# A change to a kernel

A Trainium2 kernel in raw Bass. Each change is traced through the code before it is run; then its result is given, and at the end why.

## The inputs

From the reference program:

~~~python
D_MODEL = 1024
BATCH = 1
SEQ = 256
DEPTH = 2
GRID_W = 64
CTX_LEN = 256
HEAD_DIM = 64
MIX_WIDTH = 1024
N_MOD = 9
FFN_HIDDEN = 2816
NORM_EPS = 1e-6
FOURIER_GROUPS = 4
FOURIER_WIDTH = FOURIER_GROUPS * HEAD_DIM
GLA_HEADS = 6
GLA_DK = 64
GLA_DV = 128
GLA_GATE_RANK = 16
GLA_TAU = 16.0
GLA_CHUNK = 64
CONV_GROUPS = 4
CONV_WIDTH = CONV_GROUPS * HEAD_DIM
CONV_TAPS = 3
DIFF_HEADS = 6
DIFF_DV = 2 * HEAD_DIM
Q_BLOCK = 128
ROPE_THETA = 10000.0
ROPE_AXIS_DIM = HEAD_DIM // 2
N_EVEN = (DEPTH + 1) // 2
N_ODD = DEPTH // 2
EVEN_SPLITS = (FOURIER_WIDTH, GLA_HEADS * GLA_DK, GLA_HEADS * GLA_DK, GLA_HEADS * GLA_DV, GLA_HEADS * GLA_DV, GLA_GATE_RANK, GLA_GATE_RANK)
EVEN_IN = sum(EVEN_SPLITS)
ODD_SPLITS = (CONV_WIDTH, CONV_WIDTH, CONV_WIDTH, DIFF_HEADS * 2 * HEAD_DIM, DIFF_HEADS * 2 * HEAD_DIM, DIFF_HEADS * DIFF_DV)
ODD_IN = sum(ODD_SPLITS)
N_MIXERS = 2
RET_QK_DIM = 256
RET_HEADS = D_MODEL // RET_QK_DIM
RET_V_DIM = 2 * RET_QK_DIM
RET_CHUNK = 128
def setup_inputs(seed=0):
    out = dict(first_inputs(seed))
    for name, value in second_inputs(seed + 1).items():
        if name != "x":
            out[name + "_2"] = value
    return out
def setup_inputs(seed=0):
    import zlib
    import numpy as np
    out = dict(_drawn_inputs(seed))
    spreads = {}
    factors = {'ada_b': 2.928,
     'norm_ffn1': 4.454,
     'norm_ffn2': 4.954,
     'gla_gate_b': 6.765,
     'gla_norm': 5.666,
     'conv_b': 187.438,
     'lambda_q1': 8.0,
     'lambda_k1': 8.0,
     'lambda_q2': 3.47,
     'diff_norm': 25.463,
     'rel_bias_2': 5.267}
    for name, (base, spread) in spreads.items():
        noise = np.random.default_rng([zlib.crc32(name.encode()), seed]).standard_normal(out[name].shape)
        drawn = base * np.exp(spread * noise) if base else spread * noise
        out[name] = jnp.asarray(drawn.astype(out[name].dtype))
    for name, factor in factors.items():
        out[name] = (out[name] * factor).astype(out[name].dtype)
    return out
~~~

## The kernel

This version passes the check below. Parts that the changes do not touch are left out, as marked.

~~~python
import math
from contextlib import ExitStack
import numpy as np
import concourse.bass as bass
from concourse import mybir
P = 128
F32 = mybir.dt.float32
F32R = mybir.dt.float32r
ALU = mybir.AluOpType
ACT = mybir.ActivationFunctionType
AX = mybir.AxisListType.X
D = 1024
KC = D // P
T = 256
TB = T // P
# ... lines 16 to 19 left out
EPS_LN = 1e-5
MODS = 9
GLA_HEADS, GLA_DK, GLA_DV, GLA_CHUNK, GLA_TAU = 6, 64, 128, 64, 16.0
# ... lines 23 to 26 left out
ATT_HEADS, ATT_GROUPS = 16, 3
# ... lines 28 to 47 left out
        self.name, self.sem, self.step, self.value, self.at = name, sem, step, 0, {}
# ... lines 49 to 51 left out
    def then_inc(self, signal, *events):
        signal.value += signal.step
        for event in events:
            assert self.ins is None or signal.at[event] == signal.value, (signal.name, event)
            assert self.ins is not None or event not in signal.at, (signal.name, event)
            signal.at[event] = signal.value
        if self.ins is not None:
            self.ins.then_inc(signal.sem, signal.step)
class Engine:
# ... lines 61 to 65 left out
    def wait_ge(self, signal, event):
        if self.eng is None:
            return
        n = signal.at[event]
        if n > self.waited.get(signal.name, 0):
            self.eng.wait_ge(signal.sem, n)
            self.waited[signal.name] = n
    def matmul(self, out, lhsT, rhs, start, stop, loose=False):
        return Issued(self.eng and self.eng.matmul(out, lhsT, rhs, start=start, stop=stop, skip_group_check=loose))
    def transpose(self, out, in_):
        return Issued(self.eng and self.eng.transpose(out, in_, self.k.ident[:, :]))
    def activation(self, out, in_, func, scale=1.0, bias=0.0, accum=None):
        if accum is None:
            return Issued(self.eng and self.eng.activation(out, in_, func, bias=bias, scale=scale))
        return Issued(self.eng and self.eng.activation(out, in_, func, bias=bias, scale=scale, accum_out=accum))
    def tensor_tensor(self, out, a, b, op):
        return Issued(self.eng and self.eng.tensor_tensor(out, a, b, op))
    def tensor_scalar(self, out, a, s1, op0, s2=None, op1=None):
        if s2 is None:
            return Issued(self.eng and self.eng.tensor_scalar(out, a, s1, None, op0))
        return Issued(self.eng and self.eng.tensor_scalar(out, a, s1, s2, op0, op1))
    def scalar_tensor_tensor(self, out, a, s, b, op0, op1):
        return Issued(self.eng and self.eng.scalar_tensor_tensor(out, a, s, b, op0, op1))
    def running_sum(self, out, keep, a):
        return Issued(self.eng and self.eng.tensor_tensor_scan(out, keep, a, 0.0, ALU.mult, ALU.add))
    def reciprocal(self, out, a):
        return Issued(self.eng and self.eng.reciprocal(out, a))
# ... lines 93 to 100 left out
    def bank(self, name, signal, event, hold=False, of=None):
        if of is not None:
            b = of[self.turns.get(of, 0) % len(of)]
            self.turns[of] = self.turns.get(of, 0) + 1
        else:
            while self.turn in self.holds:
                self.turn = (self.turn + 1) % 8
            b = self.turn
            self.turn = (b + 1) % 8
        if hold:
            self.holds.add(b)
        if b in self.used:
            self.wait_ge(*self.used[b])
        self.used[b] = (signal, event)
        self.k.bank_at[name] = b
        return self.k.psum[b]
# ... lines 117 to 120 left out
        self.tag, self.hi, self.lo = tag, hi, lo
class Unit:
    pass
class Kernel:
    def small(self, name, a=0, b=None):
        s, e = SMALL_AT[name]
        return self.small_t[:, s + a:(e if b is None else s + b)]
    def mod(self, layer, part):
        at = (layer * MODS + part) * KC
        return self.mod_t[:, at:at + KC, :]
    def place(self, name, at, shape, dtype=F32):
# ... lines 132 to 135 left out
    def out_of(self, name):
        return self.psum[self.bank_at[name]]
# ... lines 138 to 141 left out
def take(e, name, w, k0, kn, c0, cn, split=True, book=False, summed=False):
# ... lines 143 to 146 left out
        u.name, u.index, u.kn, u.cn, u.split, u.summed = name, len(k.stream), kn, cn, split, summed
# ... lines 148 to 204 left out
def project(e, u, c, x, n, bank, ks=range(KC), k0=0, start=True, stop=True):
    for kk in ks:
# ... lines 207 to 221 left out
    for kk in order[1:]:
        if kk in aside:
# ... lines 224 to 233 left out
    for kk in range(KC):
# ... lines 235 to 240 left out
        bank = e.bank(names[q], *taken[q])
# ... lines 242 to 247 left out
SUM_HALVES = [(part, h) for f in ("a0", "b0", "a1") for part in SUM_PARTS[f] for h in range(2)]
# ... lines 249 to 252 left out
    at = FOLDED.index(part)
# ... lines 254 to 262 left out
    layer, at = divmod(part, MODS)
    u = take(e, ("ada", part, c), k.io["ada_w"][layer], 0, KC, at * D + c * 256, 256, split=False)
    e.wait_ge(k.scalar, "cs")
    bank = e.bank(("ada", part), k.scalar, ("ada", part), hold=True) if c == 0 else k.out_of(("ada", part))
    for kk in range(KC):
        g = kk % 4
        mm = e.matmul(bank[32 * g:32 * g + 32, 0:256], k.cs[:, kk, 6 - 2 * c:38 - 2 * c], u.raw[:, kk, :], c == 0 and kk < 4,
                      c == 3 and kk >= 4, loose=True)
# ... lines 271 to 285 left out
    bank = e.bank(("fold", part), k.vector, ("mod", part))
# ... lines 287 to 289 left out
        mm = e.matmul(bank[:, 8 * j:8 * j + 8], k.ada_rows[:, rows_buffer(part), j * P:(j + 1) * P], k.fold[:, :], True, True)
# ... lines 291 to 320 left out
def dve_mod(e, part):
    k = e.k
    at = part * KC
    e.wait_ge(k.product, ("fold", part))
    e.wait_ge(k.load("small"), "small")
    bias = k.small("ada_b", at, at + KC).rearrange("p (c j o) -> p j c o", j=2, o=1).broadcast_to([P, 2, 4, 2])
    e.tensor_tensor(k.mod_t[:, at:at + KC, :].rearrange("p (c j) r -> p j c r", j=2),
                    k.out_of(("fold", part))[:, 0:16].rearrange("p (j c r) -> p j c r", j=2, c=4), bias,
                    ALU.add).then_inc(k.vector, ("mod", part))
# ... lines 330 to 342 left out
    layer, at = divmod(part, MODS)
    return take(e, ("sum", part, h, kh), e.k.io["ada_w"][layer], 4 * kh, 4, at * D + h * 512, 512, split=False,
                book=True, summed=True)
def pe_sums(e, f):
# ... lines 347 to 350 left out
    for part, h in sums_done(f, b, 1):
        acc = k.sums[SUM_HALVES.index((part, h)) % 2]
        bank = e.bank(("ada", part), k.scalar, ("ada", part), hold=True) if h == 0 else k.out_of(("ada", part))
        e.wait_ge(k.vector, ("sum", part, h, 1))
        e.wait_ge(k.pooled, "one")
        for i in range(4 * h, 4 * h + 4):
            g, at = i % 4, i // 2 % 2 * 256
            mm = e.matmul(bank[32 * g:32 * g + 32, 0:256], k.sel[:, 7 - i:39 - i], acc[:, i % 2, at:at + 256], h == 0, h == 1,
                          loose=True)
# ... lines 360 to 369 left out
def dve_sums(e, f):
# ... lines 371 to 374 left out
    for n in sum_units(f, b):
        part, h, kh = SUM_PARTS[f][n // 4], n // 2 % 2, n % 2
        u, turn = sum_unit(e, f, n), SUM_HALVES.index((part, h))
        acc = k.sums[turn % 2]
# ... lines 379 to 383 left out
        for kk in range(4):
# ... lines 385 to 418 left out
def act_square(e, nid, kk, n, done):
    k = e.k
    if done is not None:
        e.wait_ge(k.vector, done)
    if kk == 0:
        if nid:
            e.wait_ge(k.product, ("stat", nid - 1))
        e.activation(k.acc[:, 0:n], k.hT[:, 0, 0:n], ACT.Square).then_inc(k.scalar, ("square", nid, 0))
        return
    if kk >= 3:
        e.wait_ge(k.pooled, ("sum", nid, kk - 2))
    e.activation(k.sq[:, kk % 2, 0:n], k.hT[:, kk, 0:n], ACT.Square).then_inc(k.scalar, ("square", nid, kk))
def pool_square_sum(e, nid, n):
    k = e.k
    for kk in range(1, KC - 1):
        e.wait_ge(k.scalar, ("square", nid, kk))
        if kk > 1:
            e.wait_ge(k.pooled, ("sum", nid, kk - 1))
        e.tensor_tensor(k.acc[:, 0:n], k.acc[:, 0:n], k.sq[:, kk % 2, 0:n], ALU.add).then_inc(k.pooled, ("sum", nid, kk))
def pe_rows(e, ncol, outs):
    k = e.k
    for c in range(ncol):
        e.wait_ge(k.vector, ("diag", e.diags))
        e.matmul(outs[c], k.ones[:, :], k.diag[:, e.diags % 4, :], True, True).then_inc(k.product, ("row", e.diags))
        e.diags += 1
def act_std(e, name, ncol, width, eps, stat, done):
    k = e.k
# ... lines 446 to 455 stand in the diff
            e.wait_ge(k.product, ("row", e.diags - 4))
        e.tensor_scalar(k.diag[:, e.diags % 4, :], k.ident[:, :], k.rs2[:, c:c + 1], ALU.mult).then_inc(
            k.vector, ("diag", e.diags))
        e.diags += 1
def pe_keep_busy(e, n):
    k = e.k
    bank = e.bank("spare", None, None)
    del e.used[k.bank_at["spare"]]
    for _ in range(n):
        e.matmul(bank[:, 0:P], k.ident[:, :], k.ones[:, :], True, True)
def pe_rms_rows(e, nid, n, taken):
    k = e.k
    stat = e.bank(("stat", nid), k.scalar, ("std", nid))
    if nid in NORM_STEPS:
        pe_ada_one(e)
    else:
        pe_keep_busy(e, 5)
    e.wait_ge(k.pooled, ("sum", nid, KC - 2))
    for tb in range(n // P):
        e.matmul(stat[:, tb:tb + 1], k.acc[:, tb * P:(tb + 1) * P], k.ones[:, 0:1], tb == 0, False, loose=True)
    e.wait_ge(k.scalar, ("square", nid, KC - 1))
    for tb in range(n // P):
        mm = e.matmul(stat[:, tb:tb + 1], k.sq[:, (KC - 1) % 2, tb * P:(tb + 1) * P], k.ones[:, 0:1], False, True, loose=True)
    mm.then_inc(k.product, ("stat", nid))
# ... lines 480 to 483 left out
    rows = e.bank(("rows", nid), *taken, hold=True)
# ... lines 485 to 487 left out
        take(e, name, w, 0, KC, c0, 256, book=True)
# ... lines 489 to 496 left out
def act_prenorm(e, nid, n, layer, part, first):
# ... lines 498 to 501 left out
    for kk in range(KC):
        for c in range(n // T):
            cs = slice(c * T, (c + 1) * T)
            e.wait_ge(k.vector, ("scaled", nid, kk, c))
# ... lines 506 to 513 left out
def dve_prenorm(e, nid, n, layer, part, gain, first):
# ... lines 515 to 521 left out
    e.scalar_tensor_tensor(k.coef[:, :, :], k.mod(layer, part + 1), 1.0, g, ALU.add, ALU.mult).then_inc(
        k.vector, ("coef", nid))
    e.wait_ge(k.vector, ("coef", nid))
    e.wait_ge(k.product, ("row", e.diags - 1))
    rows = k.out_of(("rows", nid))
    def scaled(kk):
        if kk >= 2:
            e.wait_ge(k.scalar, (("x", nid), "hi", kk - 2))
            e.wait_ge(k.vector, (("x", nid), "lo", kk - 2))
        for c in range(n // T):
            cs = slice(c * T, (c + 1) * T)
            done = [("scaled", nid, kk, c)] + [("scaled", nid, kk)] * (c == n // T - 1)
            e.scalar_tensor_tensor(k.tmp[:, kk % 2, cs], k.hT[:, kk, cs], k.coef[:, kk, c:c + 1], rows[:, cs],
                                   ALU.mult, ALU.mult).then_inc(k.vector, *done)
    scaled(0)
    for kk in range(KC):
# ... lines 538 to 555 left out
def dve_gated(e, stage, half, kk, name, done, n):
    k = e.k
    bank = k.out_of(name)
    e.wait_ge(k.product, done)
    e.wait_ge(k.vector, ("gate", stage))
    for c in range(n // T):
        cs = slice(c * T, (c + 1) * T)
        ins = e.scalar_tensor_tensor(k.hT[:, kk, cs], bank[:, cs], k.gate[:, kk, c:c + 1], k.hT[:, kk, cs],
                                     ALU.mult, ALU.add)
    ins.then_inc(k.vector, ("h", stage, half, kk))
NORMED_BY = {"c0": 0, "att_out": 1, "c1": 2}
def dve_residual(e, stage, half, kk, name, done, first):
    k = e.k
    bank = k.out_of(name)
    e.wait_ge(k.product, done)
    if half == first:
        if stage in NORMED_BY:
            e.wait_ge(k.pooled, ("normed", NORMED_BY[stage], kk))
        ins = e.scalar_tensor_tensor(k.hT[:, kk, 0:T], k.hT[:, kk, 0:T], ALPHA, bank[:, 0:T], ALU.mult, ALU.add)
    else:
        e.wait_ge(k.vector, ("h", stage, half - 1, kk))
        ins = e.tensor_tensor(k.hT[:, kk, 0:T], k.hT[:, kk, 0:T], bank[:, 0:T], ALU.add)
    ins.then_inc(k.vector, ("h", stage, half, kk))
def pool_sum(e, stage, which):
    k = e.k
    for kk in range(KC - 1):
        e.wait_ge(k.vector, ("h", stage, 1, kk))
        if kk:
# ... lines 584 to 589 stand in the diff
    return Operand(tag, k.place("hid_hi", MID, [P, 12, 2 * T], F32R), k.place("hid_lo", MID + 24576, [P, 12, 2 * T], F32R))
def in_name(f, j, base, q):
    return (f, "in", j, base, q)
def out_name(f, half, m):
    return (f, "out", half, m)
def pe_ffn(e, f, w_in, w_out, x, n, between, gate):
    k, e.ada_owed = e.k, True
    for half, (j0, jn) in enumerate(HALVES):
# ... lines 598 to 623 left out
def act_ffn(e, f, n, between, gate, after):
    k, e.ada_owed = e.k, True
    def silu(j, q):
        e.wait_ge(k.product, in_name(f, j, 0, q))
        if j:
            e.wait_ge(k.vector, (f, "gated", j - 2, q))
        e.activation(k.sg[:, q, 0:n], k.out_of(in_name(f, j, 0, q))[:, 0:n], ACT.Silu).then_inc(k.scalar, (f, "silu", j, q))
    def hid_hi(half, j0, j, q):
        hid = hidden(k, (f, half))
        e.wait_ge(k.vector, (f, "gated", j, q))
        if half:
            e.wait_ge(k.product, (out_name(f, 0, KC - 1), 1))
        e.activation(hid.hi[:, j - j0 + q, 0:n], k.tmp[:, q, 0:n], ACT.Copy).then_inc(k.scalar, (hid.tag, "hi", j - j0 + q))
    for half, (j0, jn) in enumerate(HALVES):
        for j in range(j0, j0 + jn, 2):
            act_split(e, (f, "in", j, 0))
            if j == 0:
                for q in range(2):
                    silu(j, q)
                    hid_hi(half, j0, j, q)
            else:
                silu(j, 0)
                silu(j, 1)
                act_split(e, (f, "in", j, 1))
                hid_hi(half, j0, j, 0)
                hid_hi(half, j0, j, 1)
            between(e)
        if half == 0:
            gate(e)
        for c in range(KC // 2):
            act_split(e, (f, "out", half, c, 0))
            act_split(e, (f, "out", half, c, 1))
            after(e, half, 2 * c)
            after(e, half, 2 * c + 1)
            between(e)
def dve_ffn(e, f, n, ahead, between, gate, update):
    k, e.ada_owed = e.k, True
    def gated(half, j0, j, q):
# ... lines 662 to 664 left out
        if j == 0 and f in NORMED_BY:
            e.wait_ge(k.pooled, ("normed", NORMED_BY[f], KC - 1))
# ... lines 667 to 669 left out
        e.tensor_tensor(k.tmp[:, q, 0:n], k.out_of(in_name(f, j, 1, q))[:, 0:n], k.sg[:, q, 0:n], ALU.mult).then_inc(
            k.vector, (f, "gated", j, q))
        e.wait_ge(k.scalar, (hid.tag, "hi", j - j0 + q))
        e.tensor_tensor(hid.lo[:, j - j0 + q, 0:n], k.tmp[:, q, 0:n], hid.hi[:, j - j0 + q, 0:n].bitcast(F32),
                        ALU.subtract).then_inc(k.vector, (hid.tag, "lo", j - j0 + q))
    for half, (j0, jn) in enumerate(HALVES):
# ... lines 676 to 701 left out
def over_tiles(e, s, cols, split, out, between):
    split(e, (s, cols[0]))
# ... lines 704 to 706 left out
    for a, c in enumerate(cols[2:], 2):
        split(e, (s, c))
# ... lines 709 to 715 left out
def act_mix_out(e, s, between, after):
    e.ada_owed = True
    over_tiles(e, s, MIX_COLS, act_split, lambda i, name: after(e, 1, i), between)
# ... lines 719 to 721 left out
def pe_deep_out(e, s, w, x, n):
    k = e.k
    for c in range(KC // 2):
        names = [(s, 256 * c, q) for q in range(2)]
        banks = [e.bank(names[q], k.vector, ("h", s, 1, 2 * c + q)) for q in range(2)]
        for k0 in (0, KC):
            u = take(e, (s, c, k0), w, k0, KC, c * 256, 256)
            for q in range(2):
# ... lines 730 to 739 stand in the diff
        dve_split(e, (s, c, KC))
        for q in range(2):
            update(e, 1, 2 * c + q, (s, 256 * c, q), ((s, 256 * c, q), KC))
# ... lines 743 to 779 stand in the diff
        if split:
            e.activation(k.x2.hi[:, kk, 0:T], k.tmp[:, kk % 2, 0:T], ACT.Identity, bias=bias).then_inc(
                k.scalar, (("ln", which), "hi", kk))
        else:
            e.activation(k.hT[:, kk, 0:T], k.tmp[:, kk % 2, 0:T], ACT.Identity, bias=bias).then_inc(
# ... lines 785 to 813 stand in the diff
        e.wait_ge(k.vector, ("scaled", "ln", which, kk))
        e.tensor_scalar(k.hT[:, kk, 0:T], k.tmp[:, kk % 2, 0:T], k.small("ln_bias", which * KC + kk, which * KC + kk + 1),
                        ALU.add).then_inc(k.pooled, ("normed", which, kk))
def by_chunk(ap):
    return ap.rearrange("p (c i) -> p c i", i=GLA_CHUNK)
# ... lines 819 to 850 left out
        at = 64 * (par ^ hl)
# ... lines 852 to 856 left out
def sp_even_early(e):
    k = e.k
    t = Even(k)
    e.wait_ge(k.pooled, "gw_zeros")
# ... lines 861 to 877 left out
    bank = e.bank("even_g", k.scalar, "zg")
# ... lines 879 to 882 left out
        for tb in range(4):
# ... lines 884 to 907 left out
        bank = e.bank(("gates", m, d), k.vector, ("biased", m, d))
        e.matmul(bank[:, :], t.gw[96:128, d, m * P:(m + 1) * P], t.zg[96:128, :], True, True).then_inc(
            k.product, ("gates", m, d))
def pe_fourier(e, t, c):
    k = e.k
    bank = e.bank(("four_d", c), k.scalar, ("four_y", c))
    for s in range(2):
        along = e.bank(("four_t", 2 * c + s), k.scalar, ("four_a", 2 * c + s))
        e.wait_ge(k.load("four_t"), "four_t")
        e.wait_ge(k.vector, ("rows", 0, 3))
        for tb in range(2):
# ... lines 919 to 926 left out
def pe_pair_inside(e, t, m):
    k = e.k
    for d in range(2):
        bank = e.bank(("keys", m, d), k.scalar, ("ksn", m, d))
        e.wait_ge(k.vector, ("ks", m, d))
        for tb in range(4):
            mm = e.transpose(bank[:, tb * P:(tb + 1) * P], t.ks[:, m, d, tb * P:(tb + 1) * P])
        mm.then_inc(k.product, ("keys", m, d))
    for d in range(2):
        e.wait_ge(k.pooled, ("kd", m, d))
        e.wait_ge(k.vector, ("qd", m, d))
        banks = [e.bank(("inside", m, d, hl), k.vector, ("min", m, d, hl)) for hl in range(2)]
        for tb in range(4):
# ... lines 940 to 945 left out
    e.wait_ge(k.vector, ("rows", 1536, 3))
# ... lines 947 to 956 left out
def pe_pair_outputs(e, t, m):
    k = e.k
    banks = [e.bank(("gla", 2 * m + hl), k.vector, ("normed", "gla", 2 * m + hl), of=EVEN_HEADS) for hl in range(2)]
    for d in range(2):
        e.wait_ge(k.pooled, ("kept", m, d))
        for tb in range(4):
# ... lines 963 to 980 left out
def pe_pair_turn(e, t, m):
    k = e.k
    for hd in (2 * m, 2 * m + 1):
        bank = e.bank(("gla_turn", hd), k.vector, ("gla_y", hd), of=EVEN_HEADS)
        e.wait_ge(k.vector, ("normed", "gla", hd))
        for tb in range(4):
# ... lines 987 to 996 left out
def act_even(e):
# ... lines 998 to 1014 left out
    for c in range(3):
# ... lines 1016 to 1018 left out
        for j in range(2):
# ... lines 1020 to 1022 left out
            e.wait_ge(k.pooled, ("kd", m, 1))
# ... lines 1024 to 1046 left out
        e.activation(l, l, ACT.Ln, bias=k.one[:, 0:1]).then_inc(k.scalar, ("gate_ln", m, d))
# ... lines 1048 to 1078 left out
def act_spreads(e, t, m):
    k = e.k
    for hd in (2 * m, 2 * m + 1):
        e.wait_ge(k.product, ("gla", hd))
        e.wait_ge(k.scalar, ("gla_square", hd - 1, 3) if hd else "root_table")
        for tb in range(4):
# ... lines 1085 to 1088 left out
        e.activation(k.rs[:, 4 * hd:4 * hd + 4], k.rs[:, 4 * hd:4 * hd + 4], ACT.Sqrt, scale=1.0 / GLA_DV,
                     bias=k.eps[:, 0:1]).then_inc(k.scalar, ("gla_std", hd))
# ... lines 1091 to 1102 left out
        at = c0 - 1024
        for tb in range(4):
# ... lines 1105 to 1175 left out
def dve_inside(e, t, m):
# ... lines 1177 to 1180 left out
    for d in range(2):
        a = t.att[m][:, d, :].rearrange("p (a b) -> p a b", b=GLA_CHUNK)
        low = t.lim[:, 2 * d, :, :].broadcast_to([P, 4, GLA_CHUNK])
# ... lines 1184 to 1254 left out
    bank = e.bank(("rope", tag, i), k.vector, ("rope_sin", tag, i))
# ... lines 1256 to 1287 left out
        self.sq = k.place("df_sq", MID + 48192, [P, P])
# ... lines 1289 to 1325 left out
        bank = e.bank((s, col, j), k.scalar, ("raw", "odd", i))
# ... lines 1327 to 1332 left out
        c, tb = divmod(b, 4)
# ... lines 1334 to 1336 left out
        bank = e.bank(("odd_v", c, tb), k.vector, ("odd_v", c, tb), of=ODD_V)
# ... lines 1338 to 1377 left out
    bank = e.bank(("diff_turn", i), k.scalar, ("aT", i), of=ODD_TURN)
    e.wait_ge(k.vector, ("diff_a", i))
    for kb in range(4):
        mm = e.transpose(bank[:, kb * P:(kb + 1) * P], t.e[:, i % t.NS, 0, kb * P:(kb + 1) * P])
# ... lines 1382 to 1385 left out
    g, at = divmod(i, 4)
    bank = e.bank(("diff_o", g), k.vector, ("diff_normed", 4 * g + 3), of=ODD_SUM) if at == 0 else k.out_of(("diff_o", g))
# ... lines 1388 to 1390 left out
        mm = e.matmul(bank[:, at * P:(at + 1) * P], t.aT[:, i % t.NS, kb, :], t.v[:, kb, hd * P:(hd + 1) * P], kb == 0, kb == 3)
# ... lines 1392 to 1394 left out
    bank = e.bank(("diff_f", g), k.vector, (("mix", 1), "lo", 3 + 2 * g), of=ODD_SCORES)
    for i in range(4 * g, 4 * g + 4):
        e.wait_ge(k.vector, ("diff_normed", i))
        mm = e.transpose(bank[:, (i % 4) * P:(i % 4 + 1) * P], t.o[:, i, :])
    mm.then_inc(k.product, ("diff_f", g))
def act_odd(e):
# ... lines 1401 to 1413 left out
        bank = k.out_of((*name, j))
# ... lines 1415 to 1422 left out
    def exp(i):
        for s in range(2):
# ... lines 1425 to 1427 left out
            e.activation(t.e[:, i % t.NS, s, :], k.out_of(("diff", i, s))[:, :], ACT.Exp, scale=HD ** -0.5,
                         bias=t.sc[:, i, 2 + s:3 + s], accum=t.sc[:, i, 4 + s:5 + s]).then_inc(k.scalar, ("diff_exp", i, s))
# ... lines 1430 to 1435 left out
    def squares(g):
        e.wait_ge(k.product, ("diff_o", 4 * g + 3))
        for i in range(4 * g, 4 * g + 4):
            if i:
                e.wait_ge(k.scalar, ("diff_sq", i - 1))
            e.activation(t.sq[:, :], k.out_of(("diff_o", g))[:, (i % 4) * P:(i % 4 + 1) * P], ACT.Square,
                         accum=t.norm[:, 0, i:i + 1]).then_inc(k.scalar, ("diff_sq", i))
    def root(g):
        e.wait_ge(k.vector, ("diff_spread", g))
        e.activation(t.norm[:, 1, 4 * g:4 * g + 4], t.norm[:, 0, 4 * g:4 * g + 4], ACT.Sqrt, scale=1.0 / (2 * HD),
                     bias=k.eps[:, 0:1]).then_inc(k.scalar, ("diff_std", g))
# ... lines 1447 to 1481 left out
def dve_odd(e):
# ... lines 1483 to 1501 left out
    def spread(g):
# ... lines 1503 to 1508 left out
    def normed(g):
# ... lines 1510 to 1518 left out
    def low(g):
        e.wait_ge(k.scalar, (("mix", 1), "hi", 3 + 2 * g))
        e.scalar_tensor_tensor(t.out.lo[:, 2 + 2 * g:4 + 2 * g, :],
                               k.out_of(("diff_f", g))[:, :].rearrange("p (a b) -> p a b", a=2), k.lam[:, 6:7],
                               t.out.hi[:, 2 + 2 * g:4 + 2 * g, :].bitcast(F32), ALU.mult, ALU.subtract).then_inc(
                                   k.vector, *[(("mix", 1), "lo", 2 + 2 * g + h) for h in range(2)])
    e.tensor_scalar(k.lam[:, 6:7], k.small("diff_norm"), 1.0 - LAM_INIT, ALU.mult).then_inc(k.vector, "diff_gain")
    for b in range(12):
        c, tb = divmod(b, 4)
# ... lines 1528 to 1602 left out
class Retention:
# ... lines 1604 to 1614 left out
        self.S = k.place("rt_S", XN + 16384, [P, RET_HEADS, 384])
        self.y = k.place("rt_y", XN + 22528, [P, 2, TB, RET_DV])
        self.sq = k.place("rt_sq", XN + 30720, [P, RET_DV])
        self.out = Operand("ret", k.place("rt_hi", MID, [P, 16, T], F32R), k.place("rt_lo", MID + 32768, [P, 16, T], F32R))
        self.dst = [(self.q if m < 8 else self.k)[:, m % 8, :] for m in range(16)]
    def sums(self, hd, tb=None):
        return self.sc[:, hd, 0, :] if tb is None else self.sc[:, hd, 0, tb:tb + 1]
    def neg_mean(self, hd, tb=None):
        return self.sc[:, hd, 1, :] if tb is None else self.sc[:, hd, 1, tb:tb + 1]
    def spread(self, hd, tb=None):
        return self.sc[:, hd, 2, :] if tb is None else self.sc[:, hd, 2, tb:tb + 1]
    def rstd(self, hd, tb=None):
# ... lines 1627 to 1653 left out
        for tb in range(TB):
# ... lines 1655 to 1671 left out
    bank = e.bank(("ret_s", hd), k.vector, ("ret_S", hd))
    e.wait_ge(k.vector, ("turned", "ret", 15))
    for jb, (i0, i1, at) in enumerate(((0, T, 0), (P, T, T))):
# ... lines 1675 to 1683 left out
    bank = e.bank(("ret_o", hd, 0), k.scalar, ("ret_y", hd, 0))
    e.matmul(bank[:, :], t.S[:, hd, 0:P], t.v[:, 0, vs], True, True).then_inc(k.product, ("ret_o", hd, 0))
    bank = e.bank(("ret_o", hd, 1), k.scalar, ("ret_y", hd, 1))
# ... lines 1687 to 1691 left out
        bank = e.bank(("ret_t", hd, i), k.vector, ("ret_gated", hd, i))
# ... lines 1693 to 1708 left out
        for tb in range(TB):
# ... lines 1710 to 1716 left out
        for tb in range(TB):
# ... lines 1718 to 1722 left out
        e.activation(t.rstd(hd), t.spread(hd), ACT.Sqrt, scale=1.0 / RET_DV, bias=k.eps[:, 1:2]).then_inc(
            k.scalar, ("ret_std", hd))
# ... lines 1725 to 1766 left out
        for tb in range(TB):
# ... lines 1768 to 1793 left out
        for tb in range(TB):
# ... lines 1795 to 1816 left out
class Dilated:
# ... lines 1818 to 1832 left out
        self.bias = [[k.hT[:, 3 * h:3 * h + 3, T:2 * T] for h in range(2)], [bias1[:, h, :, :] for h in range(2)]]
# ... lines 1834 to 1837 left out
        at = (2 if r == 0 else 0) + h
        return self.sc[:, p, at:at + 1]
    def den(self, p, r, h=None):
        at = 6 if r == 0 else 4
        return self.sc[:, p, at:at + 2] if h is None else self.sc[:, p, at + h:at + h + 1]
    def inv(self, p, r, h=None):
        at = 10 if r == 0 else 8
        return self.sc[:, p, at:at + 2] if h is None else self.sc[:, p, at + h:at + h + 1]
    def rows(self, p, r, h):
# ... lines 1847 to 1852 left out
    at = 3 * (s // 2) + 2 * (s % 2)
# ... lines 1854 to 1898 left out
        bank = e.bank(("att_v", j, g), k.vector, ("att_v", j, g), of=ATT_SUM)
        for tb in range(TB):
# ... lines 1901 to 1928 left out
    pe_tiles(e, "att_out", k.io["attn_w_out"], MIX_COLS, t.out, T, taken, lambda e: None,
             {5: last_but_one, 6: lambda e: pe_att_values(e, t, t.PAIRS - 1)})
# ... lines 1931 to 1952 left out
    bank = e.bank(("att_t", p, r), k.scalar, ("pT", p, r), of=ATT_TURN)
# ... lines 1954 to 1962 left out
        bank = e.bank(("att_t", p, 3 + h), k.scalar, ("pT", p, 3 + h), of=ATT_TURN)
# ... lines 1964 to 1969 left out
    bank = e.bank(("att_o", p), k.scalar, ("att_taken", p), of=ATT_SUM)
# ... lines 1971 to 1998 left out
        bank = k.out_of(("att_t", p, r))
# ... lines 2000 to 2099 left out
def dve_att_sums0(e, t, p):
    k = e.k
    for h in range(2):
# ... lines 2103 to 2105 left out
        e.scalar_tensor_tensor(t.rows(p, 0, h), k.out_of(("att_s", p, h, 2))[:, 0:3 * P].rearrange("p (g c) -> p g c", g=3),
                               HD ** -0.5, t.bias[p][h][:, :, ::-1][:, :, P:T], ALU.mult, ALU.add).then_inc(
                                   k.vector, ("att_sum", p, h, 2))
    for h in range(2):
        e.wait_ge(k.vector, ("att_sum", p, h, 2))
        e.minus_max(t.neg_max(p, 0, h), t.rows(p, 0, h).rearrange("p g c -> p (g c)")).then_inc(k.vector, ("att_max", p, 0, h))
def pool_dilated(e):
    k = e.k
    t = Dilated(k)
    for p in range(t.PAIRS):
        for r in (1, 0):
            for h in range(2):
                E = t.rows(p, r, h)
                e.wait_ge(k.vector, ("att_inv", p, r))
                e.tensor_scalar(E, E, t.inv(p, r, h), ALU.mult).then_inc(k.pooled, ("att_p", p, r, h))
# ... lines 2121 to 2124 left out
def pe_start(e, x):
# ... lines 2126 to 2132 left out
    stat = e.bank(("stat", 0), k.scalar, ("std", 0))
# ... lines 2134 to 2136 left out
    mm.then_inc(k.product, ("stat", 0))
    rows = e.bank(("rows", 0), k.vector, ("scaled", 0, KC - 1), hold=True)
# ... lines 2139 to 2188 left out
def act_start(e):
    k, n = e.k, 2 * T
    for kk in range(KC):
        e.wait_ge(k.load(f"hT{kk // 2}"), "hT")
# ... lines 2193 to 2195 left out
        e.activation(out, k.hT[:, kk, 0:n], ACT.Square).then_inc(k.scalar, ("square", 0, kk))
# ... lines 2197 to 2199 left out
    for c in range(4):
# ... lines 2201 to 2205 left out
        for kk in range(2 * c, 2 * c + 2):
            e.wait_ge(k.vector, ("scaled", 0, kk))
# ... lines 2208 to 2211 left out
def dve_start(e):
    k, n = e.k, 2 * T
    for kk in range(1, KC):
        e.wait_ge(k.scalar, ("square", 0, kk))
        if kk > 1:
            e.wait_ge(k.vector, ("first_sum", kk - 1))
        e.tensor_tensor(k.acc[:, 0:n], k.acc[:, 0:n], k.sq[:, kk % 2, 0:n], ALU.add).then_inc(k.vector, ("first_sum", kk))
# ... lines 2219 to 2221 left out
    rows = k.out_of(("rows", 0))
    def low(kk):
        e.wait_ge(k.scalar, (("x", 0), "hi", kk))
        for r in range(2):
            cs = slice(r * T, (r + 1) * T)
            ins = e.scalar_tensor_tensor(k.x.lo[:, kk, cs], k.tmp[:, kk % 2, cs], k.mod(0, 0)[:, kk, r:r + 1],
                                         k.x.hi[:, kk, cs].bitcast(F32), ALU.add, ALU.subtract)
        ins.then_inc(k.vector, (("x", 0), "lo", kk))
    for c in range(4):
# ... lines 2231 to 2233 left out
        for part in (1, 0):
            bias = k.small("ada_b", part * KC + 2 * c, part * KC + 2 * c + 2).rearrange("p (k o) -> p k o", o=1)
            e.tensor_tensor(k.mod(0, part)[:, chunks, :], sums[:, :, 1 - part, :], bias.broadcast_to([P, 2, 2]), ALU.add).then_inc(
# ... lines 2237 to 2239 left out
        e.scalar_tensor_tensor(k.coef[:, chunks, :], k.mod(0, 1)[:, chunks, :], 1.0, gain, ALU.add, ALU.mult).then_inc(
            k.vector, ("first_coef", c))
        e.wait_ge(k.vector, ("first_coef", c))
        if c == 0:
            e.wait_ge(k.product, ("row", e.diags - 1))
        for kk in range(2 * c, 2 * c + 2):
# ... lines 2246 to 2252 left out
            ins.then_inc(k.vector, ("scaled", 0, kk))
            low(kk)
def pe_program(e):
    k, io = e.k, e.k.io
    e.wait_ge(k.load("ident"), "ident")
    e.wait_ge(k.load("small"), "small")
    e.wait_ge(k.pooled, "one")
# ... lines 2260 to 2279 left out
    for l in range(2):
# ... lines 2281 to 2284 left out
        pe_ffn(e, f"c{l}", io["ffn_w_up"][l], io["ffn_w_down"][l], Operand(("ln", 2 * l), k.x2.hi, k.x2.lo), T,
               lambda e: None, lambda e: None)
        pe_layer_norm(e, 2 * l + 1)
def act_program(e):
    k = e.k
    e.wait_ge(k.load("small"), "small")
    e.wait_ge(k.pooled, "cs_zeros")
    e.activation(k.cs[:, :, 6:8], k.small("cond").rearrange("p (k c) -> p k c", c=2), ACT.Silu).then_inc(k.scalar, "cs")
    for l, n2 in ((0, 2 * T), (1, T)):
        nid = 3 * l
        def after(stage, nid, n, last):
            def squares(e, half, kk):
                if half == last:
                    act_square(e, nid, kk, n, ("h", stage, half, kk))
            return squares
# ... lines 2300 to 2303 left out
        act_ffn(e, f"a{l}", 2 * T, lambda e: act_between(e, f"a{l}"), lambda e: None, after(f"a{l}", nid + 1, 2 * T, 1))
        act_prenorm(e, nid + 1, 2 * T, l, 3, ("odd", 768) if l else ("even", 256))
        (act_odd if l else act_even)(e)
        act_mix_out(e, ("mix", l), act_ada_step, after(("mix", l), nid + 2, n2, 1))
        act_prenorm(e, nid + 2, n2, l, 6, (f"b{l}", "in", 0, 0))
        act_ffn(e, f"b{l}", n2, lambda e: act_between(e, f"b{l}"), lambda e: None, after(f"b{l}", nid + 3, n2, 1))
    act_std(e, 6, TB, D, EPS_RMS, k.out_of(("stat", 6)), ("stat", 6))
    for kk in range(KC):
# ... lines 2312 to 2324 stand in the diff
    e.wait_ge(k.load("small"), "small")
    e.wait_ge(k.load("ident"), "ident")
    for l, n2 in ((0, 2 * T), (1, T)):
        def gated(stage, n):
            return lambda e, half, kk, name, done: dve_gated(e, stage, half, kk, name, done, n)
# ... lines 2330 to 2344 left out
    dve_diags(e, 6, TB)
    e.wait_ge(k.product, ("row", e.diags - 1))
    for kk in range(KC):
        e.scalar_tensor_tensor(k.hT[:, kk, 0:T], k.hT[:, kk, 0:T], k.small("final_norm", kk, kk + 1),
                               k.out_of(("rows", 6))[:, 0:T], ALU.mult, ALU.mult).then_inc(k.vector, ("final_norm", kk))
        e.wait_ge(k.scalar, (("x", 6), "hi", kk))
        e.tensor_tensor(k.x2.lo[:, kk, :], k.hT[:, kk, 0:T], k.x2.hi[:, kk, :].bitcast(F32), ALU.subtract).then_inc(
# ... lines 2352 to 2363 left out
def pool_program(e):
    k = e.k
    e.memset(k.cs[:, :, :], 0.0).then_inc(k.pooled, "cs_zeros")
# ... lines 2367 to 2372 left out
    e.memset(k.one[:, :], 1.0).then_inc(k.pooled, "one")
# ... lines 2374 to 2383 left out
    e.memset(k.mean, 1.0 / D).then_inc(k.pooled, "mean")
# ... lines 2385 to 2390 left out
def sp_program(e):
    k, io = e.k, e.k.io
    e.dma_start(k.small_t[:, :], io["small"]).then_inc(k.load("small"), "small")
    for i in range(4):
        e.dma_start(k.hT[:, 2 * i:2 * i + 2, :], io["hT"][:, 2 * i:2 * i + 2, :]).then_inc(k.load(f"hT{i}"), "hT")
# ... lines 2396 to 2403 left out
    for kk in range(0, KC, 2):
        e.wait_ge(k.scalar, ("normed", 3, kk + 1))
        e.dma_start(io["out"][:, kk:kk + 2, :], k.hT[:, kk:kk + 2, 0:T]).then_inc(k.load("out"), ("out", kk))
    e.wait_ge(k.load("out"), ("out", KC - 2))
def build(nc, io):
    with ExitStack() as ctx:
# ... lines 2410 to 2415 left out
        k.hT, k.small_t, k.ident = sb("hT", [P, KC, 2 * T]), sb("small", [P, SMALL_N]), sb("ident", [P, P])
        k.ones, k.eps, k.one = sb("ones", [P, P]), sb("eps", [P, 2]), sb("one", [P, 1])
        k.cs, k.fold, k.mod_t = sb("cs", [P, KC, 38]), sb("fold", [P, 8]), sb("mod", [P, 2 * MODS * KC, 2])
        k.sel = sb("sel", [P, 39])
        k.mean = k.cs[:, :, :].rearrange("p k c -> p (k c)")[:, 0:P]
        k.coef, k.gate, k.rs, k.rs2 = sb("coef", [P, KC, 2]), sb("gate", [P, KC, 2]), sb("rs", [P, 24]), sb("rs2", [P, 24])
        k.diag, k.lam = sb("diag", [P, 4, P]), sb("lam", [P, 8])
        k.raw = sb("w_raw", [P, NRAW, UNIT])
        k.whi, k.wlo = sb("w_hi", [P, NSPLIT, UNIT], F32R), sb("w_lo", [P, NSPLIT, UNIT], F32R)
        k.work = (nc.sbuf_base + 31) // 32 * 32
        assert k.work + WORK <= nc.sbuf_top
# ... lines 2427 to 2432 stand in the diff
        k.ada_rows = k.place("ada_rows", TEMPS + 14336, [P, 2, 256])
        k.sums = [k.place(f"sums{i}", MID + 49152 + 4096 * i, [P, 2, 512]) for i in range(2)]
        k.x2 = Operand(None, k.place("x2_hi", XN, [P, KC, T], F32R), k.place("x2_lo", XN + 8192, [P, KC, T], F32R))
        k.x = Operand(None, k.place("x_hi", XN, [P, KC, 2 * T], F32R), k.place("x_lo", XN + 16384, [P, KC, 2 * T], F32R))
        k.product = Signal("product", sem("s_product"))
        k.scalar, k.w_hi = Signal("scalar", sem("s_scalar")), Signal("w_hi", sem("s_w_hi"))
        k.vector, k.w_lo = Signal("vector", sem("s_vector")), Signal("w_lo", sem("s_w_lo"))
        k.pooled = Signal("pooled", sem("s_pooled"))
        k.raw_in = [Signal(f"raw{i}", sem(f"s_raw{i}"), 16) for i in range(NRAW)]
        k.bias_in = [Signal(f"bias{i}", sem(f"s_bias{i}"), 16) for i in range(4)]
        k.loads, k.bank_at = {}, {}
        k.stream, k.split, k.units, k.others = [], [], {}, []
        counting = [True]
        def after(ahead, others):
            if counting[0]:
                k.others.append((len(k.stream) + ahead, others))
        k.after = after
# ... lines 2450 to 2452 left out
        for signal in (k.product, k.scalar, k.w_hi, k.vector, k.w_lo, k.pooled, *k.raw_in, *k.bias_in, *k.loads.values()):
# ... lines 2454 to 2470 left out
def shape_constants():
# ... lines 2472 to 2493 left out
    row, col = (tok // 64).astype(f), (tok % 64).astype(f)
# ... lines 2495 to 2540 left out
def kernel(**inp):
# ... lines 2542 to 2544 left out
    small = {
# ... lines 2546 to 2568 left out
    rows = nc.dram_tensor("bias_rows", [ATT_GROUPS, ATT_HEADS, 384], F32, kind="Internal")
# ... lines 2570 to 2575 left out
~~~

## The check

Each version is built for the chip and then run in the instruction-level simulator with its race detector on. The run must end, and the outputs must be finite and agree with the reference within bounds. A version can fail by a data race, a semaphore race, a deadlock, NaN or inf, wrong values, a read of memory that it has not written, or a refusal by the build. The simulator fills memory that was never written with NaN and refuses most reads of bytes that still belong to an earlier tile. The race detector takes semaphore waits and drains, with what follows from them, as order. Queue order serves between TensorE's matmuls and transposes, except in the row-tile case below; on another engine it does not order a compute instruction's write after an earlier compute instruction's read, whatever the distance. It also counts as data races, when nothing orders them, two engines on one PSUM bank and 32-partition quadrant, reads included; two matmuls from different row tiles of one tiling mode into one bank and quadrant; and two Pool instructions in which different Q7 cores both read or both write the same 16 partitions, the cores being counted from each operand's start partition. A wait on an engine's compute instruction covers its earlier compute instructions. Most reads of SBUF or PSUM bytes last written under another tensor's name are refused, padding included.

## Change 1, to the kernel above

~~~diff
--- before.py
+++ after.py
@@ -446,10 +446,10 @@
     e.wait_ge(k.product, done)
     e.activation(k.rs[:, 0:ncol], stat[:, 0:ncol], ACT.Sqrt, scale=1.0 / width,
                  bias=k.eps[:, 0:1] if eps == EPS_RMS else k.eps[:, 1:2]).then_inc(k.scalar, ("std", name))
-def dve_diags(e, name, ncol):
+def dve_diags(e, name, ncol, std=None):
     k = e.k
     e.wait_ge(k.scalar, ("std", name))
-    e.reciprocal(k.rs2[:, 0:ncol], k.rs[:, 0:ncol]).then_inc(k.vector, ("rstd", name))
+    e.reciprocal(k.rs2[:, 0:ncol], k.rs[:, 0:ncol] if std is None else std).then_inc(k.vector, ("rstd", name))
     e.wait_ge(k.vector, ("rstd", name))
     for c in range(ncol):
         if e.diags >= 4:
@@ -584,6 +584,10 @@
             e.wait_ge(k.pooled, ("total", which, kk - 1))
             e.tensor_tensor(k.acc[:, 0:T], k.acc[:, 0:T], k.hT[:, kk, 0:T], ALU.add).then_inc(
                 k.pooled, ("total", which, kk))
+            e.wait_ge(k.scalar, ("square", "ln", which, kk))
+            if kk > 1:
+                e.wait_ge(k.pooled, ("spread", which, kk - 1))
+            e.tensor_tensor(k.spread, k.spread, k.sq[:, kk % 2, 0:T], ALU.add).then_inc(k.pooled, ("spread", which, kk))
         else:
             e.tensor_copy(k.acc[:, 0:T], k.hT[:, 0, 0:T]).then_inc(k.pooled, ("total", which, 0))
 def hidden(k, tag):
@@ -730,10 +734,12 @@
                 project(e, u, q * P, x, n, banks[q], range(k0, k0 + KC), k0, k0 == 0, k0 == KC).then_inc(
                     k.product, (names[q], k0))
             u.last = (names[1], k0)
-def act_deep_out(e, s):
+def act_deep_out(e, s, after):
     for c in range(KC // 2):
         act_split(e, (s, c, 0))
         act_split(e, (s, c, KC))
+        after(e, 1, 2 * c)
+        after(e, 1, 2 * c + 1)
 def dve_deep_out(e, s, update):
     for c in range(KC // 2):
         dve_split(e, (s, c, 0))
@@ -743,37 +749,51 @@
 LN_STAGES = ("ret_out", "c0", "att_out", "c1")
 def pe_layer_norm(e, which):
     k = e.k
-    bank = e.bank(("mean", which), k.vector, ("centred", which, KC - 2))
-    stat = e.bank(("ln_stat", which), k.scalar, ("std", ("ln", which)))
+    bank = e.bank(("mean", which), k.vector, ("centred", which, KC - 1))
+    stat = e.bank(("ln_stat", which), k.vector, ("varied", which))
     rows = e.bank(("ln_rows", which), k.vector, ("scaled", "ln", which, KC - 1), hold=True)
+    tokens = [slice(tb * P, (tb + 1) * P) for tb in range(TB)]
     e.wait_ge(k.pooled, ("total", which, KC - 2))
     e.wait_ge(k.pooled, "mean")
+    for tb in range(TB):
+        e.matmul(stat[:, tb:tb + 1], k.acc[:, tokens[tb]], k.mean[:, 0:1], tb == 0, False, loose=True)
+    e.wait_ge(k.pooled, ("spread", which, KC - 2))
+    for tb in range(TB):
+        e.matmul(stat[:, TB + tb:TB + tb + 1], k.spread[:, tokens[tb]], k.mean[:, 0:1], False, False, loose=True)
+    e.wait_ge(k.vector, ("h", LN_STAGES[which], 1, KC - 1))
+    for tb in range(TB):
+        mm = e.matmul(stat[:, tb:tb + 1], k.hT[:, KC - 1, tokens[tb]], k.mean[:, 0:1], False, True, loose=True)
+    mm.then_inc(k.product, ("mean_column", which))
+    e.wait_ge(k.scalar, ("square", "ln", which, KC - 1))
+    for tb in range(TB):
+        mm = e.matmul(stat[:, TB + tb:TB + tb + 1], k.sq[:, (KC - 1) % 2, tokens[tb]], k.mean[:, 0:1], False, True, loose=True)
+    mm.then_inc(k.product, ("square_column", which))
     e.matmul(bank[:, 0:T], k.mean, k.acc[:, 0:T], True, False)
-    e.wait_ge(k.vector, ("h", LN_STAGES[which], 1, KC - 1))
     e.matmul(bank[:, 0:T], k.mean, k.hT[:, KC - 1, 0:T], False, True).then_inc(k.product, ("mean", which))
-    pe_keep_busy(e, 6)
-    for kk in range(0, KC, 2):
-        e.wait_ge(k.scalar, ("spread", which, kk))
-        for j in range(2):
-            for tb in range(TB):
-                at = j * T + tb * P
-                mm = e.matmul(stat[:, tb:tb + 1], k.sq[:, kk // 2 % 2, at:at + P], k.ones[:, 0:1], kk + j + tb == 0, kk + j == KC - 1,
-                              loose=True)
-        mm.then_inc(k.product, ("var", which, kk))
-    pe_keep_busy(e, 6)
     pe_rows(e, TB, [rows[:, tb * P:(tb + 1) * P] for tb in range(TB)])
     if which < 3:
-        pe_keep_busy(e, 6)
+        pe_keep_busy(e, 4)
     e.release(("ln_rows", which))
+def act_ln_square(e, which, kk):
+    k = e.k
+    if kk == 0:
+        e.activation(k.rs[:, 8:9], k.eps[:, 1:2], ACT.Sqrt).then_inc(k.scalar, ("root_table", which))
+    e.wait_ge(k.vector, ("h", LN_STAGES[which], 1, kk))
+    if kk == 0 and which:
+        e.wait_ge(k.product, ("square_column", which - 1))
+    if kk >= 3:
+        e.wait_ge(k.pooled, ("spread", which, kk - 2))
+    out = k.sq[:, kk % 2, 0:T] if kk else k.spread
+    e.activation(out, k.hT[:, kk, 0:T], ACT.Square).then_inc(k.scalar, ("square", "ln", which, kk))
 def act_layer_norm(e, which, split=True):
     k = e.k
-    for kk in range(0, KC, 2):
-        e.wait_ge(k.vector, ("centred", which, kk))
-        if kk >= 4:
-            e.wait_ge(k.product, ("var", which, kk - 4))
-        e.activation(k.sq[:, kk // 2 % 2, :].rearrange("p (k n) -> p k n", k=2), k.hT[:, kk:kk + 2, 0:T],
-                     ACT.Square).then_inc(k.scalar, ("spread", which, kk))
-    act_std(e, ("ln", which), TB, D, EPS_LN, k.out_of(("ln_stat", which)), ("var", which, KC - 2))
+    stat = k.out_of(("ln_stat", which))
+    e.wait_ge(k.product, ("mean_column", which))
+    e.activation(k.rs[:, 0:TB], stat[:, 0:TB], ACT.Square).then_inc(k.scalar, ("mean_squared", which))
+    e.wait_ge(k.vector, ("clamped", which))
+    e.activation(k.rs[:, 6:6 + TB], k.rs[:, 4:4 + TB], ACT.Sqrt, bias=k.eps[:, 1:2]).then_inc(k.scalar, ("std", ("ln", which)))
+    if which in (0, 2):
+        e.activation(k.rs[:, 8:9], k.eps[:, 1:2], ACT.Silu).then_inc(k.scalar, ("silu_table", which))
     for kk in range(KC):
         bias = k.small("ln_bias", which * KC + kk, which * KC + kk + 1)
         e.wait_ge(k.vector, ("scaled", "ln", which, kk))
@@ -785,29 +805,42 @@
                 k.scalar, ("normed", which, kk))
 def dve_layer_norm(e, which, split=True):
     k = e.k
+    stat = k.out_of(("ln_stat", which))
+    e.wait_ge(k.product, ("square_column", which))
+    e.wait_ge(k.scalar, ("mean_squared", which))
+    e.tensor_tensor(k.rs[:, 2:2 + TB], stat[:, TB:2 * TB], k.rs[:, 0:TB], ALU.subtract).then_inc(k.vector, ("varied", which))
+    e.wait_ge(k.vector, ("varied", which))
+    e.tensor_scalar(k.rs[:, 4:4 + TB], k.rs[:, 2:2 + TB], 0.0, ALU.max).then_inc(k.vector, ("clamped", which))
+    dve_diags(e, ("ln", which), TB, k.rs[:, 6:6 + TB])
+    rows = k.out_of(("ln_rows", which))
     e.wait_ge(k.product, ("mean", which))
-    mean = k.out_of(("mean", which))[:, 0:T].rearrange("p (o n) -> p o n", o=1).broadcast_to([P, 2, T])
-    for kk in range(0, KC, 2):
-        e.tensor_tensor(k.hT[:, kk:kk + 2, 0:T], k.hT[:, kk:kk + 2, 0:T], mean, ALU.subtract).then_inc(
-            k.vector, ("centred", which, kk))
-    dve_diags(e, ("ln", which), TB)
-    e.wait_ge(k.product, ("row", e.diags - 1))
-    rows = k.out_of(("ln_rows", which))
-    for kk in range(KC):
+    mean = k.out_of(("mean", which))[:, 0:T]
+    def centred(kk):
+        e.tensor_tensor(k.hT[:, kk, 0:T], k.hT[:, kk, 0:T], mean, ALU.subtract).then_inc(k.vector, ("centred", which, kk))
+    def scaled(kk):
         gain = k.small("ln_gain", which * KC + kk, which * KC + kk + 1)
-        bias = k.small("ln_bias", which * KC + kk, which * KC + kk + 1)
         if kk >= 2:
+            e.wait_ge(k.pooled if split else k.scalar, ("normed", which, kk - 2))
             if split:
-                e.wait_ge(k.pooled, ("normed", which, kk - 2))
                 e.wait_ge(k.vector, (("ln", which), "lo", kk - 2))
-            else:
-                e.wait_ge(k.scalar, ("normed", which, kk - 2))
+        e.wait_ge(k.vector, ("centred", which, kk))
         e.scalar_tensor_tensor(k.tmp[:, kk % 2, 0:T], k.hT[:, kk, 0:T], gain, rows[:, 0:T], ALU.mult, ALU.mult).then_inc(
             k.vector, ("scaled", "ln", which, kk))
+    def low(kk):
+        bias = k.small("ln_bias", which * KC + kk, which * KC + kk + 1)
+        e.wait_ge(k.scalar, (("ln", which), "hi", kk))
+        e.scalar_tensor_tensor(k.x2.lo[:, kk, 0:T], k.tmp[:, kk % 2, 0:T], bias, k.x2.hi[:, kk, 0:T].bitcast(F32),
+                               ALU.add, ALU.subtract).then_inc(k.vector, (("ln", which), "lo", kk))
+    centred(0)
+    e.wait_ge(k.product, ("row", e.diags - 1))
+    scaled(0)
+    for kk in range(1, KC):
+        centred(kk)
+        scaled(kk)
         if split:
-            e.wait_ge(k.scalar, (("ln", which), "hi", kk))
-            e.scalar_tensor_tensor(k.x2.lo[:, kk, 0:T], k.tmp[:, kk % 2, 0:T], bias, k.x2.hi[:, kk, 0:T].bitcast(F32),
-                                   ALU.add, ALU.subtract).then_inc(k.vector, (("ln", which), "lo", kk))
+            low(kk - 1)
+    if split:
+        low(KC - 1)
 def pool_layer_norm(e, which):
     k = e.k
     for kk in range(KC):
@@ -2312,13 +2345,18 @@
         e.wait_ge(k.vector, ("final_norm", kk))
         e.activation(k.x2.hi[:, kk, :], k.hT[:, kk, 0:T], ACT.Copy).then_inc(k.scalar, (("x", 6), "hi", kk))
     act_retention(e)
-    act_deep_out(e, "ret_out")
+    def squares(which):
+        def after(e, half, kk):
+            if half == 1:
+                act_ln_square(e, which, kk)
+        return after
+    act_deep_out(e, "ret_out", squares(0))
     for l in range(2):
         if l:
             act_dilated(e)
-            act_mix_out(e, "att_out", lambda e: None, lambda e, half, kk: None)
+            act_mix_out(e, "att_out", lambda e: None, squares(2))
         act_layer_norm(e, 2 * l)
-        act_ffn(e, f"c{l}", T, lambda e: None, lambda e: None, lambda e, half, kk: None)
+        act_ffn(e, f"c{l}", T, lambda e: None, lambda e: None, squares(2 * l + 1))
         act_layer_norm(e, 2 * l + 1, split=l == 0)
 def dve_program(e):
     k = e.k
@@ -2427,6 +2465,7 @@
         k.placed = {}
         k.psum = [ctx.enter_context(nc.psum_tensor(f"bank{i}", [P, 512], F32)) for i in range(8)]
         k.acc = k.place("acc", TEMPS, [P, 2 * T])
+        k.spread = k.acc[:, T:2 * T]
         k.sq = k.place("sq", TEMPS + 2048, [P, 2, 2 * T])
         k.tmp = k.place("tmp", TEMPS + 6144, [P, 2, 2 * T])
         k.sg = k.sq2 = k.place("sg", TEMPS + 10240, [P, 2, 2 * T])
~~~

### Trace

1. The diff, hunk by hunk.
- `dve_diags`: optional `std` operand for the reciprocal.
- `pool_sum`: new Pool add into `k.spread` from `k.sq[:, kk % 2, 0:T]`, event `("spread", which, kk)` on `k.pooled`.
- `act_deep_out`: calls `after` for chunks 2c and 2c+1.
- `pe_layer_norm`: `stat` columns 0:2 take the mean, 2:4 the mean of squares; events `mean_column`, `square_column`; bank release events become `("centred", which, KC - 1)` and `("varied", which)`; the `var` loop is removed.
- `act_ln_square` (new): Sqrt into `k.rs[:, 8:9]`, Square into `k.spread` or `k.sq`.
- `act_layer_norm`: reads `stat[:, 0:TB]`, writes `k.rs` columns 0:2, 6:8 and 8:9.
- `dve_layer_norm`: reads `stat[:, TB:2 * TB]`, writes `k.rs` 2:4 and 4:6; centring per chunk, interleaved with `scaled` and `low`.
- `act_program`: passes `squares(which)`.
- `build`: `k.spread = k.acc[:, T:2 * T]`, a view, no new space.

2. PSUM bank `("ln_stat", which)`, TensorE against ScalarE. T = 256, P = 128, so TB = 2. TensorE issues, for which = 0:
- m1, m2: `stat[:, 0:1]`, `stat[:, 1:2]` from `k.acc`.
- m3, m4: `stat[:, 2:3]`, `stat[:, 3:4]` from `k.spread`.
- m5, m6: columns 0 and 1 from `k.hT[:, 7, ...]`; m6 carries `mm.then_inc(k.product, ("mean_column", which))`.
- `e.wait_ge(k.scalar, ("square", "ln", which, KC - 1))`.
- m7, m8: columns 2 and 3 from `k.sq[:, 1, ...]`; m8 carries `("square_column", which)`.

Each stationary operand is [128, 128], so every output covers 128 partitions, all four quadrants. ScalarE runs `e.wait_ge(k.product, ("mean_column", which))` and then `e.activation(k.rs[:, 0:TB], stat[:, 0:TB], ACT.Square)`. That wait covers m1 to m6.

Is the ScalarE read ordered against m7 and m8? For read-after-matmul, ScalarE would need `square_column`. Its only such wait is in `act_ln_square`, for `which - 1`. For matmul-after-read, TensorE would need `mean_squared`. Its only scalar wait here is for `("square", "ln", which, 7)`, which ScalarE increments before `act_layer_norm` begins. `mean_squared` is waited on by VectorE alone.

An indirect chain is also excluded: the only printed wait just before the read is `mean_column`, and anything ScalarE waited on earlier was issued while the residual `("h", stage, 1, 7)` was being produced, ahead of m5. The Trainium skill, page "PSUM — Partial Sum Buffer", states that a different address in the same bank and quadrant still collides between two engines. ScalarE reads columns 0:2 while TensorE writes columns 2:4 of the same bank with no order either way. This is a bank conflict, present for which = 0, 1, 2 and 3.

3. Same bank, VectorE. `e.tensor_tensor(k.rs[:, 2:2 + TB], stat[:, TB:2 * TB], k.rs[:, 0:TB], ALU.subtract)` follows waits on `square_column` and `mean_squared`, so it comes after both other engines. It has one PSUM input, which is legal. The next user of the bank waits on `varied`, which follows `mean_squared` and so covers the ScalarE read.

4. Accumulation bits in `stat`. Only m1 has start set (`tb == 0`), clearing the bits of the bank on all four quadrants. m2, m3 and m4 find clear bits in columns 1, 2, 3 and overwrite; m5 to m8 add. With `k.mean` = 1/D the columns hold E[x] and E[x²]. `act_layer_norm` takes Sqrt with scale 1 and `k.eps[:, 1:2]`, after a clamp at 0. The arithmetic matches a variance.

5. Can the build stop first? `e.wait_ge` looks up `signal.at[event]`. `("spread", which, kk)` exists for kk = 1..6: TensorE asks for 6, ScalarE for kk − 2 = 1..5, Pool for kk − 1 = 1..5. `("square", "ln", which, kk)` exists for kk = 0..7 from `act_deep_out` (c = 0..3), `act_mix_out` (`after(e, 1, i)`) and `act_ffn` (half 1). `("centred", which, 7)` now exists, since `centred` runs for 0..7. The removed events `var` and scalar `spread` have no printed user left. Pool operands `k.spread` and `k.sq` are SBUF. `k.rs` has 24 columns and index 8:9 fits. No refusal shows in the printed lines.

6. `k.sq` rotation and `k.spread`. ScalarE kk = 0 writes `k.spread`; kk = 1 writes slot 1; kk = 2 slot 0; kk = 3 slot 1 after `("spread", which, 1)`; kk = 7 slot 1 after spread 5. Pool kk = 1 waits for square 1, which covers square 0, so `k.spread` is written before the first add. For which ≥ 1 the wait on `("square_column", which - 1)` covers TensorE's earlier reads of `k.spread` and slot 1, and through spread 6 Pool's reads of slot 0. For which = 0, the earlier readers are norm 6's Pool sums and `("stat", 6)` matmuls; `act_std(e, 6, ...)` waits on `("stat", 6)` before. Whether mixer scratch is placed over TEMPS is in lines left out.

7. Deadlock? ScalarE waits on `("h", stage, 1, 2c+1)` after splitting units (s, c, 0) and (s, c, KC). VectorE's update needs only those units' products. Pool at kk waits for h kk and square kk; ScalarE at kk waits for spread kk − 2. All arrows point to lower or equal indices. In the norm, ScalarE waits `clamped`, VectorE then waits `std`, TensorE waits `diag`; m7 needs only square 7. No cycle forms.

8. `k.rs` columns. The `root_table` write to column 8 for which = 0 follows the even mixer's use of `k.rs[:, 8:12]` by many chained waits; it has no wait of its own. For which = 1, `root_table` writes column 8 after `silu_table` of which = 0 on the same engine; the waits in `hid_hi` on VectorE's `gated`, which consumes later Silu results, come between. Column 0:2 is rewritten after `mean_column`, which follows the previous norm's VectorE reads through the residual chain. Column 6:8 is written after `clamped` and read after `std`.

9. In-place centring. `centred(kk)` writes `k.hT[:, kk]`, newly read by ScalarE's squares and m5, m6. VectorE has waited for `mean_squared` (after all eight squares) and `("mean", which)` (after all TensorE reads, and through total 6 Pool's reads). `scaled(kk)` waits for `("centred", which, kk)`. `k.tmp[:, kk % 2]` is reused after `normed` kk − 2 and `lo` kk − 2; `low(kk - 2)` is issued at trip kk − 1 and itself waits for ScalarE's `hi`. Trip 7 ends with `low(6)` and then `low(7)`. Pool's write of `k.hT[:, kk]` waits for `scaled` kk. These accesses are ordered.

10. Weighing. The printed lines give no build refusal and no wait cycle, and the values are consistent. The one fault found is step 2: ScalarE's read of `stat[:, 0:TB]` and matmuls m7, m8 share a bank and all quadrants with no semaphore chain between them. It holds on every schedule and is first met in the layer norm after `ret_out`. The run is expected to stop there with a data race on PSUM.

Verdict before the run: it fails with a data race (chance of passing: 6 in 100).

### Result

The version failed with a data race.

~~~text
PsumBankConflict: PSUM bank conflict (core 0): Activation READ(bank7) and the earlier PE WRITE(bank7) both use PSUM bank 7, partitions 0-31, and nothing orders them: the earlier instruction is PE instruction #10765 and engine Activation is only synchronized with PE instructions through #10763.
Prior Instruction I-13234 :  PE Matmult out=[dt.float32@bank7_set+3:[[512, 128], [1, 1]]] in=[dt.float32@cs_set:[[304, 128], [1, 1]], dt.float32@sq_50_set+640:[[1024, 128], [1, 128]]] start_tensor_calc=False stop_tensor_calc=True tile_size=(128, 128) tile_position=(0, 0)  update:S[s_product]++1
Current Instruction I-21079 : ACT Activation wait:S[s_product]>=851 out=[dt.float32@rs_set:[[24, 128], [1, 2]]] in=[dt.float32@bank7_set:[[512, 128], [1, 2]], 0, 1, 0] func=ActivationFunctionType.Square  update:S[s_scalar]++1
~~~

## Trying a fix

Step 2 found this fault. Matmul #10765 is m8: `bank7_set+3` is column 3 and `sq_50_set+640` is slot 1, token block 1. ScalarE's read of columns 0:2 waits for 851, `mean_column` on m6 (#10763). It must wait for `square_column`.

~~~diff
--- before.py
+++ after.py
@@ -789,5 +789,5 @@
     k = e.k
     stat = k.out_of(("ln_stat", which))
-    e.wait_ge(k.product, ("mean_column", which))
+    e.wait_ge(k.product, ("square_column", which))
     e.activation(k.rs[:, 0:TB], stat[:, 0:TB], ACT.Square).then_inc(k.scalar, ("mean_squared", which))
     e.wait_ge(k.vector, ("clamped", which))
~~~

ScalarE's `stat` read now follows m7 and m8, and VectorE's read still follows `mean_squared`. No cycle forms: `square_column` needs square 7, which ScalarE issues before `act_layer_norm`. The same line serves all four norms. The event `mean_column` stays recorded and unused. The remaining risk is a second fault hidden behind the first, such as left-out mixer scratch over `k.spread` or `k.sq`, or the accuracy of the new variance. A pass is likely. Chance of passing: 87 in 100.

The patched version passed the check.

The run confirms that waiting for `square_column` orders ScalarE's read, with no deadlock and values within bounds; the patched version was not run on a chip. The patch cures the fault. It gives up the overlap of ScalarE's square of the means with m7 and m8, and keeps the rest of the change. The forecast's risk over mixer scratch rested on left-out lines; none showed. `mean_column` is now only an unused event.

## Why change 1 failed

The deciding rule comes from the Trainium skill, page "PSUM — Partial Sum Buffer": two engines may not use one bank and quadrant at once, even at different columns. The original kernel was protected because `act_std` read the bank only after `("var", which, KC - 2)`, which sits on the last matmul into it.

On a chip (not run), that page says an overlap raises `PSUM_COLLISION` and colliding reads mostly return wrong data. Overlap depends on timing, since TensorE first waits for `("square", "ln", which, KC - 1)`.

The trace in hindsight. Step 2 decided it, and it holds. One detail of step 6 needs correcting, without effect on the verdict: norm 6 runs with `n2` = T and touches only `k.acc[:, 0:T]` and `k.sq`, so the earlier readers of `k.spread` for which = 0 belong to the norms of width 2T, the last being norm 4. The wait on `("stat", 6)` covers them too, as a later TensorE event.

Step 2's exclusion of indirect chains rested partly on the left-out `act_split`; the message confirms that no chain reached m8. Step 6's scratch placement over TEMPS and step 8's "many chained waits" rested on left-out lines. The patched version keeps `act_ln_square`, the `k.spread` adds and the `k.rs` columns unchanged, which settles both for the check. Step 10's "first met in the layer norm after `ret_out`" is likely; the message names no `which`.

To carry over. When a change packs two results into different columns of one PSUM bank and signals them separately, check that every ScalarE or VectorE access is ordered against every matmul into that bank and quadrant, not just those into its own columns: either the access waits for the matmul, or the matmul waits for the access.
